# A change to a kernel

A Trainium2 kernel in Tile. Each change is traced through the code before it is run; then its result is given, and at the end why.

## The inputs

From the reference program:

~~~python
D_MODEL = 1024
BATCH = 1
SEQ = 256
DEPTH = 2
PLE_DIM = 256
HEAD_DIM = 64
DIFF_HEADS = 4
DIFF_QK = 2 * HEAD_DIM
DIFF_V = 2 * HEAD_DIM
FOX_HEADS = 4
FOX_DIM = HEAD_DIM
RET_HEADS = 4
RET_DIM = HEAD_DIM
WA = DIFF_HEADS * DIFF_V
WB = FOX_HEADS * FOX_DIM
WC = RET_HEADS * RET_DIM
MIX_WIDTH = WA + WB + WC
IN_SIZES = (DIFF_HEADS * DIFF_QK, DIFF_HEADS * DIFF_QK, WA, WB, WB, WB, FOX_HEADS, WC, WC, WC, WC)
IN_COLS = sum(IN_SIZES)
Q_BLOCK = 128
RET_CHUNK = 128
RET_THETA = 10000.0
D_FF_DENSE = 2816
N_EXPERTS = 8
TOP_K = 2
D_FF_EXPERT = 3584
N_DENSE = (DEPTH + 1) // 2
N_MOE = DEPTH // 2
EPS = 1e-6
NEG_INF = -1e30
kernel_name = "hymba_diff_fox_retnet_moe_trunk"
_drawn_inputs = setup_inputs
def setup_inputs(seed: int = 0) -> dict:
    key = jax.random.key(seed)
    ks = jax.random.split(key, 26)
    f32 = jnp.float32
    def nrm(k, shape, scale):
        return jax.random.normal(k, shape, f32) * scale
    def gain(k, shape):
        return 1.0 + 0.05 * jax.random.normal(k, shape, f32)
    return {
        "x": nrm(ks[0], (BATCH, SEQ, D_MODEL), 1.0),
        "p": nrm(ks[1], (DEPTH, BATCH, SEQ, PLE_DIM), 1.0),
        "norm_mix": gain(ks[2], (DEPTH, D_MODEL)),
        "w_in": nrm(ks[3], (DEPTH, D_MODEL, IN_COLS), D_MODEL ** -0.5),
        "b_forget": 3.0 + 0.5 * jax.random.normal(ks[4], (DEPTH, FOX_HEADS), f32),
        "lambda_q1": nrm(ks[5], (DEPTH, HEAD_DIM), 0.1),
        "lambda_k1": nrm(ks[6], (DEPTH, HEAD_DIM), 0.1),
        "lambda_q2": nrm(ks[7], (DEPTH, HEAD_DIM), 0.1),
        "lambda_k2": nrm(ks[8], (DEPTH, HEAD_DIM), 0.1),
        "diff_subln": gain(ks[9], (DEPTH, DIFF_V)),
        "ret_gn": gain(ks[10], (DEPTH, WC)),
        "w_out": nrm(ks[11], (DEPTH, MIX_WIDTH, D_MODEL), MIX_WIDTH ** -0.5),
        "norm_ffn": gain(ks[12], (DEPTH, D_MODEL)),
        "dense_w_gate": nrm(ks[13], (N_DENSE, D_MODEL, D_FF_DENSE), D_MODEL ** -0.5),
        "dense_w_up": nrm(ks[14], (N_DENSE, D_MODEL, D_FF_DENSE), D_MODEL ** -0.5),
        "dense_w_down": nrm(ks[15], (N_DENSE, D_FF_DENSE, D_MODEL), D_FF_DENSE ** -0.5),
        "router": nrm(ks[16], (N_MOE, D_MODEL, N_EXPERTS), D_MODEL ** -0.5),
        "moe_w_gate": nrm(ks[17], (N_MOE, N_EXPERTS, D_MODEL, D_FF_EXPERT), D_MODEL ** -0.5),
        "moe_w_up": nrm(ks[18], (N_MOE, N_EXPERTS, D_MODEL, D_FF_EXPERT), D_MODEL ** -0.5),
        "moe_w_down": nrm(ks[19], (N_MOE, N_EXPERTS, D_FF_EXPERT, D_MODEL), D_FF_EXPERT ** -0.5),
        "ple_norm": gain(ks[20], (DEPTH, D_MODEL)),
        "ple_gate": nrm(ks[21], (DEPTH, D_MODEL, D_MODEL), D_MODEL ** -0.5),
        "ple_proj": nrm(ks[22], (DEPTH, PLE_DIM, D_MODEL), PLE_DIM ** -0.5),
        "final_norm": gain(ks[23], (D_MODEL,)),
    }
def setup_inputs(seed=0):
    import zlib
    import numpy as np
    out = dict(_drawn_inputs(seed))
    spreads = {}
    factors = {'ple_norm': 4.411}
    for name, (base, spread) in spreads.items():
        noise = np.random.default_rng([zlib.crc32(name.encode()), seed]).standard_normal(out[name].shape)
        drawn = base * np.exp(spread * noise) if base else spread * noise
        out[name] = __import__('jax').numpy.asarray(drawn.astype(out[name].dtype))
    for name, factor in factors.items():
        out[name] = (out[name] * factor).astype(out[name].dtype)
    return out
~~~

## The kernel

This version passes the check below. Parts that the changes do not touch are left out, as marked.

~~~python
import math
from contextlib import ExitStack, nullcontext
import numpy as np
import concourse.bass as bass
import concourse.tile as tile
from concourse import mybir
from concourse.bass import ds
from concourse._compat import with_exitstack
FT = mybir.dt.float32
FR = mybir.dt.float32r
I32 = mybir.dt.int32
AF = mybir.ActivationFunctionType
OP = mybir.AluOpType
PSUM = bass.MemoryType.PSUM
D = 1024
S = 256
NT = 2
KD = D // 128
DEPTH = 2
PLE = 256
FD = 2816
FE = 3584
NE = 8
N1 = NE - 1
CAP = 128
PCAP = 64
NPACK = 3
ORDER = (0, 6, 5, 1, 4, 3, 2)
EPS = 1e-6
NEG = -1e30
QA, KA, VA, QB, KB, VB, FB, QC, KC, VC, GC, END = 0, 512, 1024, 1536, 1792, 2048, 2304, 2308, 2564, 2820, 3076, 3332
_WIDTHS = [("ident", 128), ("mask", 384), ("tri", 128), ("cos", 256), ("sin", 256), ("decay", 4 * 256),
           ("slots", 128), ("below", 64), ("crow", 3), ("experts", 8), ("slots2", 128),
           ("base", NT * (NE - 1)), ("tok", NT)]
_AT = {}
# ... lines 36 to 39 left out
NCONST = _n
WMAX = 8 * 260
def _constants():
    c = np.zeros((128, NCONST), np.float32)
    def put(name, a):
        lo, hi = _AT[name]
        c[:, lo:hi] = np.asarray(a, np.float64).reshape(128, hi - lo)
# ... lines 47 to 57 left out
    for t in range(NT):
        for w, sc in ((0, 1.0), (1, 0.125)):
            r = slice(t * 128, (t + 1) * 128)
            cs[:, t, w, :32] = cs[:, t, w, 32:] = co[r] * sc
            sn[:, t, w, :32] = -si[r] * sc
            sn[:, t, w, 32:] = si[r] * sc
    put("cos", cs)
    put("sin", sn)
# ... lines 66 to 80 left out
    put("base", np.broadcast_to(np.tile(np.arange(NE - 1) * 128 + 1, NT), (128, NT * (NE - 1))))
# ... lines 82 to 84 left out
def hymba_trunk(ctx: ExitStack, tc: tile.TileContext, A: dict, out: bass.AP, stop=None, dump=None):
    nc = tc.nc
    V, G, ACT, PE = nc.vector, nc.gpsimd, nc.scalar, nc.tensor
    pool = lambda name, bufs=1, **k: ctx.enter_context(tc.tile_pool(name=name, bufs=bufs, **k))
    scoped = lambda name, bufs=1, side="left": tc.tile_pool(name=name, bufs=bufs, side=side, reuse_waits="tile")
# ... lines 90 to 94 left out
    def mmtile():
        return psum.tile([128, 512], FT, name="mm", tag="mm")
    def aux():
        return psum.tile([128, 512], FT, name="aux", tag="aux")
    h = cp.tile([128, NT, D], FT, name="h")
    ident = cp.tile([128, 128], FT, name="ident")
    mhalf = cp.tile([128, 8], FT, name="mhalf")
    G.memset(mhalf, -0.5)
    ones = cp.tile([128, 128], FT, name="ones")
    G.memset(ones, 1.0)
    C = {}
    def load(t, src):
        nc.sync.dma_start(t, src)
        return t
    def const(name, p):
        lo, hi = _AT[name]
        C[name] = load(p.tile([128, hi - lo], FT, name="c_" + name), A["consts"][:, lo:hi])
        return C[name]
    def bcast(row, n, p, name, **k):
        return load(p.tile([128, n], FT, name=name, **k),
                    bass.AP(tensor=row.tensor, offset=row.offset, ap=[[0, 128], [1, n]]))
    HALF = (slice(0, 512), slice(512, 1024))
    def load_x(t):
        for n in range(2):
            load(h[:, t, HALF[n]], A["x"][0, t * 128:(t + 1) * 128, HALF[n]])
    g_row = gp.tile([128, D], FT, name="gain")
# ... lines 121 to 127 left out
    class Ring:
        def __init__(self, p, raw, parts):
            self.p, self.parts = p, parts
            self.pools = [[p, raw, 0]]
        def widen(self, p, raw):
            self.pools.append([p, raw, round(raw * min(q[2] / q[1] for q in self.pools))])
        def buffer(self, at=None):
            q = min(self.pools, key=lambda q: (q[2] + 1) / q[1]) if at is None else self.pools[at]
            q[2] += 1
            return q[0].tile([128, WMAX], FT, name="raw", tag="raw", bufs=q[1])
        def fetch(self, src, nk, n, pieces=1, at=None):
            r = self.buffer(at)
            v = r[:, :nk * n].rearrange("p (k n) -> p k n", k=nk)
            w = src.rearrange("(k p) n -> p k n", p=128)
            for j in range(pieces):
                k = slice(j * nk // pieces, (j + 1) * nk // pieces)
                load(v[:, k], w[:, k])
            return v, nk, n
        def unit(self, src, nk=None, n=None, scale=None, pieces=1, halves=2, at=None):
            v, nk, n = self.fetch(src, nk, n, pieces, at) if not isinstance(src, tuple) else src
            m = nk // halves
            his, los = (self.p.tile([128, WMAX], FR, name=z, tag=z, bufs=self.parts)[:, :nk * n]
# ... lines 150 to 166 left out
    def mm(o, a, b, start, stop):
        return PE.matmul(o, a, b, start=start, stop=stop, skip_group_check=True)
# ... lines 169 to 181 left out
    def tok_mm(o, x, ks, unit, n0, n, t, start, stop):
        r = slice(t * 128, (t + 1) * 128)
        return steps(o, unit, ks, lambda w, j: w[:, j, n0:n0 + n], x, r, True, start, stop)
    def col_mm(o, x, ks, unit, c0, start, stop):
        steps(o, unit, ks, lambda w, j: w[:, j, c0:c0 + 128], x, slice(0, S), False, start, stop)
    def split(hi, lo, src):
        ins = ACT.copy(hi, src)
        V.tensor_tensor(lo, src, hi.bitcast(FT), op=OP.subtract)
        return ins
    def rsqrt_mean(ss, n, scale=1.0):
        v = small.tile([128, 8], FT, name="rs_v")
        r = small.tile([128, 8], FT, name="rs_r")
        G.tensor_scalar(v[:, :n], ss, scale, EPS, op0=OP.mult, op1=OP.add)
        G.tensor_tensor(r[:, :n], v[:, :n], mhalf[:, :n], op=OP.pow)
        return r
    sums = {}
    def squares(t, c):
        ss = small.tile([128, 1], FT, name="rms_ss", bufs=8)
        sq = work.tile([128, 512], FT, name="sq")
        ACT.activation(sq[:, :c.stop - c.start], h[:, t, c], AF.Square, accum_out=ss)
        if t in sums:
            tot = small.tile([128, 1], FT, name="rms_tot")
            G.tensor_tensor(tot, sums[t], ss, op=OP.add)
            ss = tot
        sums[t] = ss
    def add_h(t, c, a, scale=None):
        if scale is None:
            V.tensor_tensor(h[:, t, c], h[:, t, c], a, op=OP.add)
        else:
            V.scalar_tensor_tensor(h[:, t, c], a, scale, h[:, t, c], op0=OP.mult, op1=OP.add)
        squares(t, c)
    def rms_scale(t):
        return rsqrt_mean(sums.pop(t), 1, 1.0 / D)[:, :1]
    def scale_row(r, p):
        ps = aux()
        for t in range(NT):
            mm(ps[:, t * 128:(t + 1) * 128], r[t].to_broadcast([128, 128]), ident, True, True)
        row = p.tile([128, S], FT, name="scale_row", bufs=1)
        ACT.copy(row, ps[:, :S])
        return row
    def turn(src, x, t, k0=0, n=4):
        ps = aux()
        for j in range(n):
            PE.transpose(ps[:, j * 128:(j + 1) * 128], src[:, j * 128:(j + 1) * 128], ident)
        v = ps[:, :n * 128].rearrange("p (k n) -> p k n", k=n)
        r = slice(t * 128, (t + 1) * 128)
        return split(x[0][:, k0:k0 + n, r], x[1][:, k0:k0 + n, r], v)
    def gain(row):
        return bcast(row, D, gp, "gain")
    def new_x(p):
        xh = p.tile([128, KD, S], FR, name="xh", tag="xh")
        xl = p.tile([128, KD, S], FR, name="xl", tag="xl")
        return xh, xl
    def rows_turned(p, xnp, g):
        x = new_x(p)
        for t in range(NT):
            xn = xnp.tile([128, D], FT, name="xn", tag="xn")
            for n in range(2):
                V.tensor_tensor(xn[:, HALF[n]], h[:, t, HALF[n]], g[n] if isinstance(g, list) else g[:, HALF[n]],
                                op=OP.mult)
                turn(xn[:, HALF[n]], x, t, 4 * n)
        return x, [rms_scale(t) for t in range(NT)]
    KS = (4, 6, 0, 2)
    def mixer(i, ring, xp, xnp, mp, wk, first=None):
# ... lines 246 to 250 left out
        K = {}
# ... lines 252 to 268 left out
        def constants(c0):
            if c0 == QC:
                if i == 0:
                    const("tri", cp)
                K["crow"] = const("crow", mp)
                K["cos"], K["sin"] = const("cos", mp), const("sin", mp)
                K["mask"] = const("mask", mp)
                K["decay"] = const("decay", mp)
            elif c0 == VC:
                K["rgn"] = bcast(A["ret_gn"][i], 256, mp, "rgn")
                diff_lambda()
        def col_half(c0, o, half):
            u = ring.unit(win[:, c0 + half * 256:c0 + half * 256 + 256], 8, 256)
            for j in range(2):
                ps = mmtile()
                col_mm(ps[:, :S], x, range(8), u, j * 128, True, True)
                V.tensor_tensor(o[:, 2 * half + j], ps[:, :S], r_row, op=OP.mult)
        otok = [xnp.tile([128, D], FT, name="xn", tag="xn") for t in range(NT)]
        PARTS = ((0, 128, slice(0, 128), slice(0, 128)), (128, 384, slice(128, 256), slice(0, 256)))
        def scores_pair(q, k, extra=None):
            pss = [aux() for j in range(2)]
            for n, (a, b, qs, ks) in enumerate(PARTS):
                for j in range(2):
                    mm(pss[j][:, a:b], q(j)[:, qs], k(j)[:, ks], n == 0, extra is None)
            if extra is not None:
                for a, b, qs, ks in PARTS:
                    for j in range(2):
                        mm(pss[j][:, a:b], extra(j)[0][:, qs], extra(j)[1][:, ks], False, True)
            return pss
        def softmax_head(ps, s):
            nz = wk.tile([128, 384], FT, name="nz")
            nm = small.tile([128, 2], FT, name="nm")
            for j, (a, b) in enumerate(((0, 128), (128, 384))):
                V.tensor_tensor_reduce(nz[:, a:b], ps[:, a:b], K["mask"][:, a:b], scale=-0.125, scalar=3e38,
                                       op0=OP.add, op1=OP.min, accum_out=nm[:, j:j + 1])
            e = wk.tile([128, 384], FT, name="e", bufs=6)
            for j, (a, b) in enumerate(((0, 128), (128, 384))):
                ACT.activation(e[:, a:b], nz[:, a:b], AF.Exp, bias=nm[:, j:j + 1], scale=-1.0,
                               accum_out=s[:, j:j + 1])
            return e
        def turn_w(w):
            ps = aux()
            for j in range(3):
                PE.transpose(ps[:, j * 128:(j + 1) * 128], w[:, j * 128:(j + 1) * 128], ident)
            wt = wk.tile([128, 384], FT, name="wt")
            ACT.copy(wt, ps[:, :384])
            return wt
        def av(o, wt, v, c0, n):
            c = slice(c0, c0 + n)
            mm(o[:, 0], wt[:, :128], v[:, 0, c], True, True)
            mm(o[:, 1], wt[:, 128:256], v[:, 0, c], True, False)
            mm(o[:, 1], wt[:, 256:], v[:, 1, c], False, True)
        va = mp.tile([128, NT, 512], FT, name="va")
        qa = mp.tile([128, 4, S], FT, name="qa")
        ka = mp.tile([128, 4, S], FT, name="ka")
        def diff_lambda():
            lq = mp.tile([128, 4, 64], FT, name="lq")
# ... lines 326 to 330 left out
            ls = small.tile([128, 2], FT, name="ls")
            le = small.tile([128, 2], FT, name="le")
            nlam = mp.tile([128, 1], FT, name="nlam")
            lj = wk.tile([128, 64], FT, name="lj", bufs=1)
# ... lines 335 to 340 left out
        def diff_scores(p):
            s = small.tile([128, 4], FT, name="ds")
            r = [slice(64 * j, 64 * j + 64) for j in range(2)]
            pss = scores_pair(lambda j: qa[r[j], p], lambda j: ka[r[j], p])
            es = [softmax_head(pss[j], s[:, 2 * j:2 * j + 2]) for j in range(2)]
            V.reciprocal(s, s)
# ... lines 347 to 353 left out
        def diff_out(p):
# ... lines 355 to 358 left out
            ss = small.tile([128, 2], FT, name="dss")
            for t in range(NT):
                sq = wk.tile([128, 128], FT, name="sq", bufs=1)
# ... lines 362 to 366 left out
        vb = mp.tile([128, NT, 256], FT, name="vb")
        fb = mp.tile([128, NT, 4], FT, name="fb")
        qkb = mp.tile([128, 4, S], FT, name="qkb")
        def vb_evict(t, ps):
            ACT.activation(vb[:, t], ps[:, :256], AF.Copy, scale=r[t])
            V.scalar_tensor_tensor(fb[:, t], ps[:, 256:260], r[t], bf, op0=OP.mult, op1=OP.add)
        def fox_rows():
            fz = small.tile([128, NT, 4], FT, name="fz", bufs=1)
            fe = small.tile([128, NT, 4], FT, name="fe", bufs=1)
# ... lines 376 to 381 left out
            sp = wk.tile([128, 2, NT, 4, 32], FT, name="rot_a", bufs=1)
            G.memset(sp, 0.0)
            for z, sc in ((0, 8.0), (1, -8.0)):
                c = 2 - 2 * z
                V.tensor_scalar(sp[:, z, :, :, c:c + 2], fe[:, :, :, None].to_broadcast([128, NT, 4, 2]), sc, None,
                                op0=OP.mult)
            for z in range(2):
# ... lines 389 to 394 left out
                rh = wk.tile([128, S], FR, name="row_h", bufs=1)
                row = mp.tile([128, S], FR, name=f"row{z}")
                ACT.copy(rh, ps[:, :S])
                rt = wk.tile([128, S], FT, name="row_t", bufs=1)
# ... lines 399 to 401 left out
        def fox_scores(p):
            r = [slice(64 * j, 64 * j + 64) for j in range(2)]
            rr = [slice(32 * (2 * p + j), 32 * (2 * p + j) + 4) for j in range(2)]
            pss = scores_pair(lambda j: qkb[r[j], p], lambda j: qkb[r[j], 2 + p],
                              lambda j: (K["row", 0][rr[j]], K["row", 1][rr[j]]))
            for j in range(2):
                s = small.tile([128, 2], FT, name="fs", bufs=4)
                e = softmax_head(pss[j], s)
                V.reciprocal(s, s)
                K["e", 2 * p + j] = e, s
        def fox_out(hd):
            e, s = K.pop(("e", hd))
            wt = turn_w(e)
            ps = aux()
            o = ps[:, :128].rearrange("p (t n) -> p t n", t=NT)
            av(o, wt, vb, hd * 64, 64)
            for t in range(NT):
                V.tensor_scalar(otok[t][:, 512 + hd * 64:576 + hd * 64], o[:, t], s[:, t:t + 1], None, op0=OP.mult)
        qkc = mp.tile([128, 4, S], FT, name="qkc")
        vc = mp.tile([128, NT, 256], FT, name="vc")
        gc = mp.tile([128, NT, 256], FT, name="gc")
        oc = mp.tile([128, NT * 4, 64], FT, name="oc")
        def rotate(t, ps):
# ... lines 425 to 427 left out
            a = wk.tile([128, 2, 4, 64], FT, name="rot_a", bufs=1)
            b = wk.tile([128, 2, 4, 64], FT, name="rot_b", bufs=1)
# ... lines 430 to 440 left out
        def ret_scores(hd):
            dec = K["decay"].rearrange("p (h n) -> p h n", h=4)
            r = slice(64 * (hd % 2), 64 * (hd % 2) + 64)
            q, k = qkc[r, hd // 2], qkc[r, 2 + hd // 2]
            ps = aux()
            mm(ps[:, :256], k[:, :128], q, True, True)
            mm(ps[:, 256:384], k[:, 128:], q[:, 128:], True, True)
            at = wk.tile([128, 384], FT, name="at", bufs=4)
            V.tensor_tensor(at[:, :256], ps[:, :256], dec[:, hd], op=OP.mult)
            V.tensor_tensor(at[:, 256:], ps[:, 256:384], dec[:, hd, :128], op=OP.mult)
            K["at", hd] = at
        def ret_out():
# ... lines 453 to 457 left out
            mu = small.tile([128, 8], FT, name="mu", bufs=1)
# ... lines 459 to 461 left out
            sq = wk.tile([128, 2, 4, 64], FT, name="rot_b", bufs=1).rearrange("p w h d -> p (w h) d")
            ACT.activation(sq, oc, AF.Square)
            va8 = small.tile([128, 8], FT, name="va8", bufs=1)
# ... lines 465 to 470 left out
        def gc_evict(t, ps):
            ACT.activation(gc[:, t], ps[:, :256], AF.Silu, scale=r[t])
# ... lines 473 to 479 left out
        fox_scores(0)
        tok_chunks((VC, 256, lambda t, ps: V.tensor_scalar(vc[:, t], ps[:, :256], r[t], None, op0=OP.mult)))
        fox_scores(1)
        col_half(QA, qa, 0)
# ... lines 484 to 494 left out
        col_half(KA, ka, 1)
        tok_chunks((VA, 512, lambda t, ps: ACT.activation(va[:, t], ps, AF.Copy, scale=r[t])))
        diff_scores(2)
        diff_out(0)
# ... lines 499 to 502 left out
        def turn_o(k):
            for t in range(NT):
                turn(otok[t][:, k * 128:(k + 2) * 128], ox, t, k, 2)
# ... lines 506 to 515 left out
    def project_out(i, ring, ox, after=None, before=None):
# ... lines 517 to 529 left out
    def ple_turned(i, p):
        pt = p.tile([128, NT, 2 * PLE], FT, name="ptok", tag="xn")[:, :, :PLE]
        for t in range(NT):
            load(pt[:, t], A["p"][i, 0, t * 128:(t + 1) * 128, :])
        px = p.tile([128, 2, 2, S], FR, name="px", tag="xn")
        px = px[:, 0], px[:, 1]
        for t in range(NT):
            turn(pt[:, t], px, t, 0, 2)
        return px
    def ple_part(pp, px, u, t, n):
        ps = mmtile()
        last = tok_mm(ps, px, range(2), u, n * 512, 512, t, True, True)
        ACT.copy(pp[:, t, HALF[n]], ps)
        return last
    def ple_rows(pp, px, u):
        for t in range(NT):
            for n in range(2):
                ple_part(pp, px, u, t, n)
    def ple_gate(i, ring, at=None):
        g = load(small.tile([128, KD], FT, name="gcol", bufs=2), A["ple_norm"][i].rearrange("(k p) -> p k", p=128))
        w = A["ple_gate"][i]
        raws = [[ring.fetch(w[kk * 512:(kk + 1) * 512, n * 512:(n + 1) * 512], 4, 512, at=at)
                 for kk in range(2)] for n in range(2)]
        return lambda n, kk: ring.unit(raws[n][kk], scale=g[:, 4 * kk:4 * kk + 4])
    def ple(xp, pp, wk, gate, done=None):
        x = new_x(xp)
# ... lines 556 to 568 left out
        for n in range(2):
            if n > 0:
                us = [gate(n, kk) for kk in range(2)]
            for t in range(NT):
                w = 256 if done and n == t == 1 else 512
                for c0 in range(n * 512, (n + 1) * 512, w):
# ... lines 575 to 578 left out
                    sg = wk.tile([128, 512], FT, name="ple_sg")[:, :w]
# ... lines 580 to 584 left out
    def dense(ring, xp, xnp, fp, between):
# ... lines 586 to 590 left out
        NF = FD // 256
        prev = None
        def down(f, hx):
            u = ring.unit(wd[f * 256:(f + 1) * 256, :], 2, D)
            for t in range(NT):
                for n in range(2):
                    tok_mm(y[t][n], hx, range(2), u, n * 512, 512, t, f == 0, f == NF - 1)
                    if f == NF - 1:
                        add_h(t, HALF[n], y[t][n], r[t])
        for f in range(NF):
# ... lines 601 to 603 left out
            hx = (fp.tile([128, 2, S], FR, name="hh"), fp.tile([128, 2, S], FR, name="hl"))
# ... lines 605 to 612 left out
            for j in range(2):
                sg = fp.tile([128, S], FT, name="sg")
# ... lines 615 to 629 left out
    def routing(ring, ep, logits, g, below, experts, base, tok, fill):
        below = below.rearrange("p (e j) -> p e j", e=NE)
        xrow = ring.buffer()[:, :NT * D].rearrange("p (t d) -> p t d", t=NT)
        lg = ep.tile([128, NT, NE], FT, name="lg", bufs=1)
        rank = ep.tile([128, NT, NE], FT, name="rank", bufs=1)
        sel = ep.tile([128, NT, NE], FT, name="sel", bufs=1)
        gate = ep.tile([128, NT, NE], FT, name="gate", bufs=1)
        slot = ep.tile([128, NT, NE], FT, name="slot", bufs=1)
        s1 = ep.tile([128, 4], FT, name="s1", bufs=1)
        rs = ep.tile([128, NT], FT, name="rs", bufs=1)
        def row(t, n):
            V.tensor_tensor(xrow[:, t, HALF[n]], h[:, t, HALF[n]], g[:, HALF[n]], op=OP.mult)
        for t in range(NT):
            l = lg[:, t]
            V.tensor_copy(l, logits[t][:, :NE])
            G.tensor_copy(rs[:, t:t + 1], rms_scale(t))
            cmp = ep.tile([128, 2, NE, NE], FT, name="cmp", bufs=2)
# ... lines 647 to 660 left out
        xd = dp.tile([S, D], FT, name="xd")
        rsd = dp.tile([S, 1], FT, name="rsd")
        listed = dp.tile([NE * 128 + S, 1], I32, name="listed")
        nobody = ep.tile([128, NE + NT], I32, name="nobody", bufs=1)
        G.memset(nobody, 0)
        G.dma_start(listed.rearrange("(p k) o -> p (k o)", p=128), nobody)
        for t in range(NT):
            G.dma_start(xd[t * 128:(t + 1) * 128, :], xrow[:, t])
            G.dma_start(rsd[t * 128:(t + 1) * 128, :], rs[:, t:t + 1])
        ps = aux()
# ... lines 671 to 679 left out
        def gates():
            for t in range(NT):
                V.tensor_scalar(lg[:, t], lg[:, t], rs[:, t:t + 1], None, op0=OP.mult)
                V.tensor_reduce(s1[:, t:t + 1], lg[:, t], axis=mybir.AxisListType.X, op=OP.max, negate=True)
                ex = ep.tile([128, NE], FT, name="ex", bufs=2)
                ACT.activation(ex, lg[:, t], AF.Exp, bias=s1[:, t:t + 1])
                V.scalar_tensor_tensor(ex, ex, 1.0, sel[:, t], op0=OP.mult, op1=OP.mult,
                                       accum_out=s1[:, 2 + t:3 + t])
                V.reciprocal(s1[:, 2 + t:3 + t], s1[:, 2 + t:3 + t])
                V.tensor_scalar(gate[:, t], ex, s1[:, 2 + t:3 + t], None, op0=OP.mult)
            in_places(gate, gate_at)
        cnt = ps[:, 2 * NE:3 * NE]
        key = ep.tile([128, NE], FT, name="key", bufs=1)
        who = ep.tile([128, N1, N1], FT, name="who", bufs=1)
        hot = ep.tile([128, N1, N1], FT, name="hot_at", bufs=1)
        place = ep.tile([128, N1], FT, name="place", bufs=1)
        who_f = ep.tile([1, N1], FT, name="who_f", bufs=1)
        who_i = ep.tile([1, N1], I32, name="who_i", bufs=1)
        slot_at = ep.tile([128, NT, N1], FT, name="slot_at", bufs=1)
        gate_at = ep.tile([128, NT, N1], FT, name="gate_at", bufs=1)
        caps = ep.tile([128, NE], FT, name="caps", bufs=1)
        cmax = ep.tile([128, 1], FT, name="cmax", bufs=1)
        cmax_i = ep.tile([1, 1], I32, name="cmax_i", bufs=1)
        sq = [128, N1, N1]
        counts = ep.tile([128, NE], FT, name="counts", bufs=1)
        code = ep.tile([128, NT, N1], FT, name="code", bufs=1)
        dest = ep.tile([128, 2, NT], FT, name="dest", bufs=1)
        none = ep.tile([128, 2, NT], FT, name="none", bufs=1)
        dest_i = ep.tile([128, 2, NT], I32, name="dest_i", bufs=1)
        tok_i = ep.tile([128, NT], I32, name="tok_i", bufs=1)
        rows_i = ep.tile([128, N1], I32, name="rows_i", bufs=1)
        V.tensor_copy(counts, cnt)
        def in_places(src, dst):
            for t in range(NT):
                V.tensor_tensor(who, hot, src[:, t, None, 1:].to_broadcast(sq), op=OP.mult)
                V.tensor_reduce(dst[:, t], who, axis=mybir.AxisListType.X, op=OP.add)
        def places():
            V.scalar_tensor_tensor(key, counts, float(NE), experts, op0=OP.mult, op1=OP.add)
            V.tensor_tensor(who, key[:, 1:, None].to_broadcast(sq), key[:, None, 1:].to_broadcast(sq), op=OP.is_gt)
            V.tensor_reduce(place, who, axis=mybir.AxisListType.X, op=OP.add)
            V.tensor_tensor(hot, place[:, None, :].to_broadcast(sq), experts[:, :N1, None].to_broadcast(sq),
                            op=OP.is_equal)
            V.tensor_tensor(who[0:1], hot[0:1], experts[0:1, None, 1:].to_broadcast([1, N1, N1]), op=OP.mult)
            V.tensor_reduce(who_f, who[0:1], axis=mybir.AxisListType.X, op=OP.add)
            V.tensor_copy(who_i, who_f)
            in_places(slot, slot_at)
            V.memset(caps[:, :1], 0.0)
            V.tensor_scalar(caps[:, 1:], place, float(NPACK), float(PCAP - CAP), op0=OP.is_lt, op1=OP.mult)
            V.tensor_tensor(key, counts, caps, op=OP.subtract)
            V.tensor_reduce(cmax, key, axis=mybir.AxisListType.X, op=OP.max)
            V.tensor_copy(cmax_i, cmax[0:1])
            list_rows()
        def list_rows():
            for c, cap in ((slice(0, NPACK), PCAP), (slice(NPACK, N1), CAP)):
                V.tensor_scalar(code[:, :, c], slot_at[:, :, c], float(cap), None, op0=OP.is_lt)
            V.scalar_tensor_tensor(code, slot_at, -0.5, code, op0=OP.is_gt, op1=OP.mult)
# ... lines 736 to 750 left out
            for p0 in range(0, 128, PCAP):
                for j in range(NPACK):
                    G.dma_start(rows_i[p0:p0 + PCAP, j:j + 1], listed[j * 128:j * 128 + PCAP, :])
        return xrow, slot, gate, rs, cmax_i, gates, places, who_i, slot_at, gate_at, caps, xd, rsd, rows_i
    def moe(ring, ep, slots, slots2, experts, routed, ready, before_end):
        xrow, slot, gate, rs, cmax_i, gates, places, who_i, slot_at, gate_at, caps, xd, rsd, rows_i = routed
        wg, wu, wd = A["moe_w_gate"][0], A["moe_w_up"][0], A["moe_w_down"][0]
        def rows(w, e, r0, n, c):
            if isinstance(e, int):
                return w[e, r0:r0 + n, c]
            return w[ds(e, 1), r0:r0 + n, c].rearrange("o r c -> (o r) c")
        todo = []
        def step():
            if todo:
                todo.pop(0)()
        class Job:
            at = None
            def __init__(self, e, col, gcol, xrow):
                self.e, self.col, self.gcol, self.xrow = e, col, gcol, xrow
                self.y = None
            def tiles(self):
                self.pe = ep.tile([128, NT, 128], FT, name="pe")
                self.pt = ep.tile([128, NT, 128], FR, name="pt")
                self.rs = ep.tile([128, 1], FT, name="rs_slot")
            def choose(self, names):
                for t in range(NT):
                    V.tensor_scalar(self.pe[:, t], names, self.col(t), None, op0=OP.is_equal)
            def gathered(self, ps, at, k, n):
                for t in range(NT):
                    mm(ps[:, at:at + n], self.xrow[:, t, k * 128:(k + 1) * 128], self.pe[:, t, :n], t == 0, t == NT - 1)
            def back(self):
                ps = aux()
                for t in range(NT):
                    PE.transpose(ps[:, t * 128:(t + 1) * 128], self.pe[:, t], ident)
                ACT.copy(self.pt, ps[:, :256].rearrange("p (t n) -> p t n", t=NT))
            def scales(self):
                ps = aux()
                for t in range(NT):
                    mm(ps[:, :1], self.pe[:, t], rs[:, t:t + 1], t == 0, t == NT - 1)
                ACT.copy(self.rs, ps[:, :1])
            def prepare(self):
                self.tiles()
                xh, xl = (ep.tile([128, KD, 128], FR, name="xgh"), ep.tile([128, KD, 128], FR, name="xgl"))
                self.x = xh, xl
                def gather(k0):
                    ps = aux()
                    for j in range(4):
                        self.gathered(ps, j * 128, k0 + j, 128)
                    split(xh[:, k0:k0 + 4], xl[:, k0:k0 + 4], ps.rearrange("p (k n) -> p k n", k=4))
                return [lambda: self.choose(slots), lambda: gather(0), lambda: gather(4), self.scales, self.back]
            def unit(self, src, nk, n, pieces=1):
                return ring.unit(src, nk, n, pieces=pieces, halves=1, at=self.at)
            def passes(self, os, x, ks, unit, start, stop):
                ks = list(ks)
                (wh,), (wl,) = unit
                for z, (w, xs) in enumerate(((wh, x), (wl, x[:1]))):
                    for n, o in enumerate(os):
                        q = [(y[:, k], w[:, j, n * 512:(n + 1) * 512]) for j, k in enumerate(ks) for y in xs]
                        for i, (a, b) in enumerate(q):
                            mm(o, a, b, start and z == i == 0, stop and z == 1 and i == len(q) - 1)
            def up(self, part, c0, n):
                w = (wg, wu)[part]
                ps = [mmtile() for z in range(n // 512)]
                nk = 2048 // n
                for k in range(0, KD, nk):
                    u = (ready.pop(0) if ready else
                         self.unit(rows(w, self.e(), k * 128, nk * 128, slice(c0, c0 + n)), nk, n))
                    self.passes(ps, self.x, range(k, k + nk), u, k == 0, k == KD - nk)
                    step()
                return ps
            def gate_out(self, ps, n):
                self.sg = ep.tile([128, 1024], FT, name="sg", bufs=1)
                for z in range(n // 512):
                    ACT.activation(self.sg[:, HALF[z]], ps[z], AF.Silu, scale=self.rs)
            def up_out(self, ps, n):
                for z in range(n // 512):
                    V.scalar_tensor_tensor(self.sg[:, HALF[z]], ps[z], self.rs, self.sg[:, HALF[z]], op0=OP.mult,
                                           op1=OP.mult)
                return self.sg
            def turn(self, sg, n):
                ps = [aux() for z in range(n // 512)]
                for j in range(n // 128):
                    PE.transpose(ps[j // 4][:, j % 4 * 128:j % 4 * 128 + 128], sg[:, j * 128:(j + 1) * 128], ident)
                return ps
            def hidden(self, ps, n):
                hx = (ep.tile([128, 8, 128], FR, name="hxh", bufs=1), ep.tile([128, 8, 128], FR, name="hxl", bufs=1))
                for z in range(n // 512):
                    k = slice(4 * z, 4 * z + 4)
                    split(hx[0][:, k], hx[1][:, k], ps[z].rearrange("p (k n) -> p k n", k=4))
                return hx
            def down_units(self, c0, n, pieces):
                return [self.unit(rows(wd, self.e(), r, 256, slice(0, D)), 2, D, pieces)
                        for r in range(c0, c0 + n, 256)]
            def down(self, c0, hx, us):
                if c0 == 0:
                    self.y = [aux() for n in range(2)]
                for i, u in enumerate(us):
                    self.passes(self.y, hx, range(2 * i, 2 * i + 2), u, c0 == i == 0,
                           c0 + (i + 1) * 256 == FE)
                if c0 + len(us) * 256 == FE:
                    self.scatter()
            def scatter(self):
                yx = (ep.tile([128, D], FR, name="yxh", tag="hxh", bufs=1),
                      ep.tile([128, D], FR, name="yxl", tag="hxl", bufs=1))
                for n in range(2):
                    split(yx[0][:, HALF[n]], yx[1][:, HALF[n]], self.y[n])
                def add(t, n):
                    ps = aux()
                    for z in range(2):
                        mm(ps, self.pt[:, t], yx[z][:, HALF[n]], z == 0, z == 1)
                    V.scalar_tensor_tensor(h[:, t, HALF[n]], ps, self.gcol(t), h[:, t, HALF[n]], op0=OP.mult,
                                           op1=OP.add)
                for t in range(NT):
                    for n in range(2):
                        todo.append(lambda t=t, n=n: add(t, n))
        class Late(Job):
            at = 0
        class Listed(Job):
            names, n = slots, 128
            def __init__(self, j):
                super().__init__(lambda: es[j], lambda t: slot_at[:, t, j:j + 1], lambda t: gate_at[:, t, j:j + 1], None)
                self.j = j
            def fetch(self):
                self.tiles()
                self.xg = gp.tile([128, D], FT, name="gain")
                for n, o, src in ((self.n, self.xg, xd), (128, self.rs, rsd)):
                    G.indirect_dma_start(o[:n], None, src[:, :],
                                         bass.IndirectOffsetOnAxis(ap=rows_i[:n, self.j:self.j + 1], axis=0))
            def turned(self, ps, at, k):
                PE.transpose(ps[:, at:at + self.n], self.xg[:self.n, k * 128:(k + 1) * 128], ident[:self.n, :self.n])
            def prepare(self):
                xh, xl = (ep.tile([128, KD, 128], FR, name="xgh"), ep.tile([128, KD, 128], FR, name="xgl"))
                self.x = xh, xl
                def turn(k0):
                    ps = aux()
                    for j in range(4):
                        self.turned(ps, j * 128, k0 + j)
                    split(xh[:, k0:k0 + 4], xl[:, k0:k0 + 4], ps.rearrange("p (k n) -> p k n", k=4))
                return [lambda: self.choose(self.names), lambda: turn(0), lambda: turn(4), self.back]
        class Halves(Listed):
            names, n = slots2, PCAP
            def prepare(self):
                self.x = ep.tile([128, KD, PCAP], FT, name="xgp", tag="xgh")
                def turn():
                    ps = aux()
                    for k in range(KD):
                        self.turned(ps, k * PCAP, k)
                    ACT.copy(self.x, ps.rearrange("p (k n) -> p k n", k=KD))
                return [lambda: self.choose(self.names), turn, self.back]
            def unit(self, src, nk, n, pieces=1):
                return self.early.pop(0) if self.early else ring.fetch(src, nk, n, pieces)[0]
            early = ()
            def begin(self, n):
                self.early = [ring.fetch(rows((wg, wu)[i % 2], self.e(), i // 2 * 256, 256, slice(0, 1024)), 2, 1024,
                                         at=1)[0] for i in range(n)]
            def passes(self, os, x, ks, w, start, stop):
                for n, o in enumerate(os):
                    for j, k in enumerate(ks):
                        r = slice(j % 2 * PCAP, (j % 2 + 1) * PCAP)
                        mm(o[r], x[:, k], w[:, j, n * 512:(n + 1) * 512], start and j < 2, stop and j >= len(ks) - 2)
            def up(self, part, c0, n):
                if part == 0:
                    self.out = [mmtile() for z in range(n // 512)]
                nk = 2048 // n
                for k in range(part * KD // 2, (part + 1) * KD // 2, nk):
                    c = slice(c0, c0 + n)
                    us = [self.unit(rows(w, self.e(), k * 128, nk * 128, c), nk, n) for w in (wg, wu)]
                    for z, o in enumerate(self.out):
                        for j in range(nk):
                            for q, w in enumerate(us):
                                mm(o[q * PCAP:(q + 1) * PCAP], self.x[:, k + j], w[:, j, HALF[z]], k + j == 0,
                                   k + j == KD - 1)
                    step()
                    step()
                return self.out
            def gate_out(self, ps, n):
                pass
            def up_out(self, ps, n):
                sg = ep.tile([128, 1024], FT, name="sg", bufs=1)
                for z in range(n // 512):
                    if z == 0:
                        V.tensor_scalar(sg[:, HALF[z]], ps[z], self.rs, None, op0=OP.mult)
                    else:
                        ACT.activation(sg[:, HALF[z]], ps[z], AF.Copy, scale=self.rs)
                return sg
            def hidden(self, ps, n):
                hx = ep.tile([128, 8, PCAP], FT, name="hxp", tag="hxh", bufs=1)
                vs = [p.rearrange("p (k n) -> p k n", k=4) for p in ps]
                for z, v in enumerate(vs):
                    ACT.activation(hx[:, 4 * z:4 * z + 4], v[:, :, :PCAP], AF.Silu)
                for z, v in enumerate(vs):
                    k = slice(4 * z, 4 * z + 4)
                    V.tensor_tensor(hx[:, k], hx[:, k], v[:, :, PCAP:], op=OP.mult)
                return hx
        CUTS = [(c, min(1024, FE - c)) for c in range(0, FE, 1024)]
        def run(jobs, between=None, ready=False, later=()):
            if not ready:
                steps = jobs[0].prepare()
                for s in steps[:-1]:
                    s()
                todo.append(steps[-1])
            if between:
                between()
            line = [*jobs, *later]
            cuts = [(job, i) for job in range(len(jobs)) for i in range(len(CUTS))]
            back = None
            for cut in cuts + [None]:
                if cut:
                    job, (c0, n) = jobs[cut[0]], CUTS[cut[1]]
                    pg = job.up(0, c0, n)
                if back:
                    pt = back[0].turn(back[3], back[2])
                if cut:
                    pu = job.up(1, c0, n)
                    with tc.issue_after(ring.split[0].ins):
                        job.gate_out(pg, n)
                if back:
                    with tc.issue_after(ring.split[0].ins), tc.issue_after(ring.split[1].ins):
                        hx = back[0].hidden(pt, back[2])
                    us = back[0].down_units(back[1], back[2], 1 if cut else 2)
                if cut:
                    with tc.issue_after(ring.split[1].ins) if cut != cuts[-1] else nullcontext():
                        side = job.up_out(pu, n)
                if back:
                    back[0].down(back[1], hx, us)
                if cut:
                    back = (job, c0, n, side)
                    if cut[1] == 1 and cut[0] + 1 < len(line):
                        todo.extend(line[cut[0] + 1].prepare())
                        if cut[0] + 2 < len(line):
                            todo.append(line[cut[0] + 2].fetch)
            while todo:
                step()
        ei = ep.tile([128, 1], FT, name="ei", bufs=1)
        hot = ep.tile([128, NE], FT, name="hot", bufs=1)
        se = ep.tile([128, NT, 2], FT, name="se", bufs=1)
        def overflow():
            V.memset(ei, 0.0)
            n_max = nc.values_load(cmax_i[0:1, 0:1], min_val=0, max_val=S + CAP - PCAP)
            with tc.If(n_max > CAP):
                xrow = ring.buffer(2)[:, :NT * D].rearrange("p (t d) -> p t d", t=NT)
                for t in range(NT):
                    load(xrow[:, t], xd[t * 128:(t + 1) * 128, :])
                for t in range(NT):
                    V.tensor_tensor(slot[:, t], slot[:, t], caps, op=OP.subtract)
                with tc.For_i(0, NE, 1) as e:
                    V.tensor_scalar(hot, experts, ei, None, op0=OP.is_equal)
                    V.tensor_scalar(ei, ei, 1.0, None, op0=OP.add)
                    for t in range(NT):
                        for z, src in ((0, slot), (1, gate)):
                            hj = ep.tile([128, NE], FT, name="hj", bufs=2)
                            V.scalar_tensor_tensor(hj, hot, 1.0, src[:, t], op0=OP.mult, op1=OP.mult,
                                                   accum_out=se[:, t, z:z + 1])
                    for s0 in range(CAP, S + CAP - PCAP, 128):
                        sc = ep.tile([128, NT], FT, name="sc", bufs=2)
                        V.tensor_scalar(sc, se[:, :, 0], float(-s0), None, op0=OP.add)
                        pass
        es = {}
        def know():
            places()
            jobs[1].fetch()
            for j in ORDER:
                es[j] = nc.values_load(who_i[0:1, j:j + 1], engines=(mybir.EngineType.SP,), min_val=1,
                                       max_val=NE - 1)
        def between():
            todo.append(know)
            todo.append(gates)
        jobs = ([Job(lambda: 0, lambda t: slot[:, t, 0:1], lambda t: gate[:, t, 0:1], xrow)]
                + [(Halves if j < NPACK else Listed)(j) for j in ORDER])
        run(jobs[:1], between, later=jobs[1:2])
        jobs[1].begin(7)
        halves = ring.split
        overflow()
        ring.split = halves
        run(jobs[1:], jobs[2].fetch, ready=True)
        before_end()
    def store():
        for t in range(NT):
            nc.sync.dma_start(out[0, t * 128:(t + 1) * 128, :], h[:, t])
    ring = Ring(pool("ring"), 4, 3)
    stack = ctx.enter_context(ExitStack())
    load_x(1)
    first = ring.fetch(A["w_in"][0][:, VB:VB + 260], 8, 260, 2)
    for t in range(NT):
        for n in range(2):
            squares(t, HALF[n])
    def scaled_router():
        g = gain(A["norm_ffn"][1])
        rt = load(cp.tile([128, KD, NE], FT, name="router"), A["router"][0].rearrange("(k p) e -> p k e", p=128))
        gc = load(small.tile([128, KD], FT, name="gcol", bufs=2), A["norm_ffn"][1].rearrange("(k p) -> p k", p=128))
        V.tensor_tensor(rt, rt, gc[:, :, None].to_broadcast([128, KD, NE]), op=OP.mult)
        return g, rt
    with scoped("xt", 2, "right") as xp, scoped("xn", 2, "right") as xnp:
        with scoped("mix0") as mp, scoped("mixw0", 2) as wk:
            ox = mixer(0, ring, xp, xnp, mp, wk, first)
            project_out(0, ring, ox)
        if stop == "mix0":
            return store()
        with scoped("ffn", 2) as fp, scoped("ple0") as pl:
            pp = pl.tile([128, NT, D], FT, name="pp")
            dense(ring, xp, xnp, fp, lambda: ple_rows(pp, ple_turned(0, xnp), ring.unit(A["ple_proj"][0], 2, D)))
            gate = ple_gate(0, ring)
            if stop == "ffn0":
                return store()
            ple(xp, pp, fp, gate)
            if stop == "ple0":
                return store()
        with scoped("mix1") as mp, scoped("mixw1", 2) as wk:
            ox = mixer(1, ring, xp, xnp, mp, wk)
            hT = g1 = rg = None
            def prepare_route():
                nonlocal hT, g1, rg
                hT = xp.tile([128, KD, S], FT, name="hT", tag="xh")
                g1, rg = scaled_router()
            logits = [None, None]
            def turn_h(t, n):
                ps = aux()
                for j in range(4):
                    k = 4 * n + j
                    PE.transpose(ps[:, j * 128:(j + 1) * 128], h[:, t, k * 128:(k + 1) * 128], ident)
                r = slice(t * 128, (t + 1) * 128)
                return ACT.copy(hT[:, 4 * n:4 * n + 4, r], ps.rearrange("p (k n) -> p k n", k=4))
            def score(t, n):
                if n == 0:
                    logits[t] = aux()
                for k in range(4 * n, 4 * n + 4):
                    mm(logits[t][:, :NE], hT[:, k, t * 128:(t + 1) * 128], rg[:, k], k == 0, k == KD - 1)
            def after(t, n):
                if (t, n) != (1, 1):
                    turn_h(t, n)
                if (t, n) == (1, 0):
                    score(0, 0)
                    score(0, 1)
            project_out(1, ring, ox, after, prepare_route)
        if stop == "mix1":
            return store()
        rp = stack.enter_context(scoped("ringB"))
        pl = stack.enter_context(scoped("ple1"))
        ring.widen(rp, 7)
        slots, below, experts, slots2, base, tok = [
            const(n, pl) for n in ("slots", "below", "experts", "slots2", "base", "tok")]
        pp = pl.tile([128, NT, D], FT, name="pp")
        with tc.high_priority(60):
            px = ple_turned(1, xnp)
        unit = ring.unit(A["ple_proj"][1], 2, D)
        first = ring.unit(A["moe_w_gate"][0, 0, :256, :1024], 2, 1024, halves=1)
        with tc.issue_after(ple_part(pp, px, unit, 0, 0).ins):
            turned = turn_h(1, 1)
            score(1, 0)
            score(1, 1)
        def fill():
            ple_part(pp, px, unit, 0, 1)
            ple_part(pp, px, unit, 1, 0)
            ple_part(pp, px, unit, 1, 1)
        routed = routing(ring, pl, logits, g1, below, experts, base, tok, fill)
    gates = []
    with scoped("moe", 2, "right") as ep, scoped("ringC", 1, "right") as rc:
        ring.widen(rc, 1)
        moe(ring, ep, slots, slots2, experts, routed, [first], lambda: gates.append(ple_gate(1, ring, 1)))
    if stop == "moe":
        return store()
    with scoped("xt1", 1, "right") as xp, scoped("xn1", 2, "right") as xnp:
        g = gain(A["final_norm"])
        o = [xnp.tile([128, D], FT, name="xn", tag="xn") for t in range(NT)]
        def finish(t, n):
            if n == 0:
                V.tensor_tensor(o[t][:, HALF[0]], h[:, t, HALF[0]], g[:, HALF[0]], op=OP.mult)
                return
            r = rms_scale(t)
            ACT.activation(o[t][:, HALF[0]], o[t][:, HALF[0]], AF.Copy, scale=r)
            V.scalar_tensor_tensor(o[t][:, HALF[1]], h[:, t, HALF[1]], r, g[:, HALF[1]], op0=OP.mult,
                                   op1=OP.mult)
            for z in range(2):
                nc.sync.dma_start(out[0, t * 128:(t + 1) * 128, HALF[z]], o[t][:, HALF[z]])
        ple(xp, pp, xnp, gates[0], finish)
    stack.close()
_INS = ['x', 'p', 'norm_mix', 'w_in', 'b_forget', 'lambda_q1', 'lambda_k1', 'lambda_q2', 'lambda_k2', 'diff_subln',
        'ret_gn', 'w_out', 'norm_ffn', 'dense_w_gate', 'dense_w_up', 'dense_w_down', 'router', 'moe_w_gate',
        'moe_w_up', 'moe_w_down', 'ple_norm', 'ple_gate', 'ple_proj', 'final_norm']
_OUTS = [((1, S, D), 'float32')]
def kernel(**inputs):
    import concourse.bacc as _bacc
    from concourse.bass_utils import run_bass_kernel_spmd as _run
    nc = _bacc.Bacc("TRN2", target_bir_lowering=False, num_devices=1)
    arrays, aps = {}, {}
    for name in _INS + ["consts"]:
        a = _constants() if name == "consts" else np.ascontiguousarray(inputs[name])
        arrays[f"in_{name}_dram"] = a
        aps[name] = nc.dram_tensor(f"in_{name}_dram", a.shape, mybir.dt.from_np(a.dtype), kind="ExternalInput").ap()
    shape, dtype = _OUTS[0]
    o = nc.dram_tensor("out_0_dram", shape, mybir.dt.from_np(np.dtype(dtype)), kind="ExternalOutput").ap()
    with tile.TileContext(nc) as tc:
        hymba_trunk(tc, aps, o)
    r = _run(nc, [arrays], core_ids=[0])
    return r.results[0]["out_0_dram"]
~~~

## The check

Each version is built for the chip and then run in the instruction-level simulator with its race detector on. The run must end, and the outputs must be finite and agree with the reference within bounds. A version can fail by a data race, a semaphore race, a deadlock, NaN or inf, wrong values, a read of memory that it has not written, or a refusal by the build. The simulator fills memory that was never written with NaN and refuses most reads of bytes that still belong to an earlier tile. Tile gives a tile its slot at its first write; tiles of one tag take their slots in the order in which the code first writes them, while other ready work may be reordered; a deadlock over slots is found when the kernel is built.

## Change 1, to the kernel above

~~~diff
--- before.py
+++ after.py
@@ -1004,7 +1004,7 @@
                     for s0 in range(CAP, S + CAP - PCAP, 128):
                         sc = ep.tile([128, NT], FT, name="sc", bufs=2)
                         V.tensor_scalar(sc, se[:, :, 0], float(-s0), None, op0=OP.add)
-                        pass
+                        if s0 == CAP: run([Late(lambda: e, lambda t: sc[:, t:t + 1], lambda t: se[:, t, 1:2], xrow)])
         es = {}
         def know():
             places()
~~~

### Trace

1. The diff has one hunk. Inside `for s0 in range(CAP, S + CAP - PCAP, 128)` the `pass` becomes `if s0 == CAP: run([Late(lambda: e, ...)])`. Touched: ep tags pe, pt, rs_slot, xgh, xgl, sg, hxh, hxl; ring pool 0 (`at = 0`); PSUM tags mm and aux; the `xrow` of `ring.buffer(2)`; `h`; `todo`; `ring.split`.

2. Loop trips: the range is (128, 320, 128), so s0 = 128 and 256, and only the first runs a job. Is the second window ever needed? Names 0..127 minus the offset cover slots 128..255. Expert 0 and the large places have caps 0, and 256 tokens end at slot 255 (`slot_at, -0.5 ... is_gt` shows slots from 0). Places below 3 gain 64 through `slot - caps`. At least five of the seven experts hold as much as place 2 or more, with 512 picks in all, so such a count is at most 102, giving slot 165. Window 256 is empty, so the guard loses nothing.

3. Names: `Late`, `run`, `e`, `sc`, `se`, `xrow` are all bound before the call. `choose` reads `self.col(t)`, that is `sc`, in `prepare`, which `run` executes at once because `ready` is False. The later rebinding of `sc` at s0 = 256 follows. `gcol` reads `se` inside `add`, which `while todo: step()` drains before `run` returns. `se` is rewritten only in the next trip, past the loop's back edge.

4. Is `todo` empty on entry? `run(jobs[:1], ...)` ends with the same drain, and `begin(7)` adds nothing. So `know`, `gates` and `jobs[1].prepare()` are finished, and no foreign step lands in the loop body. With `later=()` `line` has length 1, so `cut[0] + 1 < len(line)` is false.

5. Data read: `xrow` is loaded from `xd`, both halves, ahead of the loop. `gathered` multiplies it by `pe`, both FT, as job 0 does. `scales` takes `rs`, a bufs=1 tile from routing. `up` calls `rows(w, self.e(), ...)`: `e` is no int, so the `ds(e, 1)` slice is used, the same form as the listed jobs, on `nc.sync`. `ready` was emptied by job 0's first `ready.pop(0)`.

6. Slots in ep (2 per tag): job 0 has finished, jobs[1] holds one pe, pt, rs_slot and xgh until its own run. Late takes the other one. Could `jobs[2].fetch` then wait for ever? Its rs_slot may take Late's, released after the block; even waiting for jobs[1]'s would only hold the gather, and jobs[1]'s matmuls need nothing from jobs[2]. hxh, hxl and sg have one buffer, used cut after cut exactly by job 0's sequence. No deadlock, and no tag grows, since every shape is one that `Job` already uses.

7. Ring: `begin(7)` holds all seven raw buffers `at=1` across the overflow. Does Late ask for one? `Job.unit` passes `at=self.at`, which is 0, so only the four-buffer pool is used, and `xrow` occupies pool 2. Late fetches 8+8+8+4 = 28 for up and 14 for down: 42 counts on pool 0. Later unguided fetches therefore lean on pools 1 and 2 for about 84 fetches. That cuts prefetch depth; a DMA then waits for the earlier readers of its buffer, which do not depend on it.

8. Order edges: `tc.issue_after(ring.split[0].ins)` needs a split in the same body. Late's first `up` goes through `ring.unit` before the first use. The body of `unit` is partly left out, but job 0 used the same route. Afterwards `ring.split = halves` restores the outer instructions, which matters because `Halves.unit` uses `ring.fetch` and sets no split of its own.

9. PSUM: jobs[1] holds no bank across the block (its `turn` and `back` were copied out by ACT). Late needs two y banks, two for `turn`, and mm banks, the peak job 0 already had. Accumulation groups open with start on a fresh tile. In `scatter`, VectorE reads one PSUM input and writes `h` in SBUF, which is legal: the Trainium skill allows one tensor input from PSUM. Each `add` touches its own half of `h`, with Tile ordering repeats.

10. Weighing: the block runs only when `n_max > CAP`; it then adds the rows beyond capacity once, with their gate. The riskiest access is the weight fetch during held early buffers, closed by `at = 0`. The forecast is that the build finds slots, and the outputs agree.

Verdict before the run: it passes the check (chance of passing: 88 in 100).

### Result

The version passed the check.

## Why change 1 passed

A near version deadlocked:

~~~text
DeadlockException: Deadlock detected!
Tile gain_8377 (needed by I-8380, InstDMACopy from kernel.py::877) is waiting for a slot of tag 'gain' (without tag= or offset=, a tile's tag is its name) of pool 'gains' (bufs=1); all of that tag's slots are held by gain_8156.
Tile xgh_6338 (needed by I-6305, BassTileConditionalBlock from kernel.py::990) is waiting for a slot of tag 'xgh' (without tag= or offset=, a tile's tag is its name) of pool 'moe' (bufs=2); only 1 of that tag's slots is held (by xgp_5792), but this control-flow block can't start until as many are free as its body uses.
[cut]
~~~

From that version to this one:

~~~diff
--- before.py
+++ after.py
@@ -989,5 +989,5 @@
             n_max = nc.values_load(cmax_i[0:1, 0:1], min_val=0, max_val=S + CAP - PCAP)
             with tc.If(n_max > CAP):
-                xrow = ring.buffer(1)[:, :NT * D].rearrange("p (t d) -> p t d", t=NT)
+                xrow = ring.buffer(2)[:, :NT * D].rearrange("p (t d) -> p t d", t=NT)
                 for t in range(NT):
                     load(xrow[:, t], xd[t * 128:(t + 1) * 128, :])
@@ -1005,5 +1005,5 @@
                         sc = ep.tile([128, NT], FT, name="sc", bufs=2)
                         V.tensor_scalar(sc, se[:, :, 0], float(-s0), None, op0=OP.add)
-                        run([Late(lambda: e, lambda t: sc[:, t:t + 1], lambda t: se[:, t, 1:2], xrow)])
+                        if s0 == CAP: run([Late(lambda: e, lambda t: sc[:, t:t + 1], lambda t: se[:, t, 1:2], xrow)])
         es = {}
         def know():
@@ -1019,5 +1019,5 @@
                 + [(Halves if j < NPACK else Listed)(j) for j in ORDER])
         run(jobs[:1], between, later=jobs[1:2])
-        jobs[1].begin(3)
+        jobs[1].begin(7)
         halves = ring.split
         overflow()
~~~

`run` sits inside the Python loop `for s0 in range(CAP, S + CAP - PCAP, 128)`, whose values are 128 and 256. The guard `if s0 == CAP:` lets only 128 through, so the block's body makes one `Late` job and one tile of tag `xgh`.

That tag has two slots (`scoped("moe", 2, "right")`). One is held across the block by `jobs[1]`, a `Halves`. Its `xgp` tile, `tag="xgh"`, was filled before `overflow()` and is read only in `run(jobs[1:], ...)`. One held plus one used makes two.

Without the guard there were two `run` calls, hence two `Late` jobs with an `xgh` tile each. The message shows it: `xgh_6338`, needed by the conditional block, finds one slot held by `xgp_5792`, and the block "can't start until as many are free as its body uses". Two are needed and one is free. The holder's readers stand behind the block, so neither moves. The rule comes from the message; the counts come from the code.

The `gain` wait is likely a consequence, since both its tiles carry ids far above the block's 6305.

Skipping 256 loses no row. Only places below 3 shift by 64, and the third smallest of seven counts is at most 512/5, that is 102, so the last such slot is 165. Unshifted slots end at 255.

On a chip. No chip run of this version is shown, and a pass in the simulator leaves that open.

The trace in hindsight. Step 6 decided it: `jobs[1]` holds one `xgh` and "Late takes the other one". It did not use the rule that the block needs all its slots before it starts, and step 2 used the guard only to count rows.

False steps:
- Step 6, "holds one pe": `back` is the last reader of `pe`, and step 4 has it drained before the block.
- Step 7, "about 84": 42 on four buffers is a ratio of 10.5, so 73.5 + 10.5 = 84. The seven from `begin` and the one `xrow` are already counted, leaving about 76 if the pools start level.
- Step 10 named the weight fetch as riskiest; the near run broke on `xgh`.

Step 8 rests on the left-out `unit`, step 9 on the left-out PSUM pools. The result settles the deadlock doubt.

To carry over. When a job is emitted inside a conditional block, count for each tag the slots its unrolled body uses (its tiles, but no more than `bufs`: here `hxh`, with one buffer, passes although the body makes several), add those held across the block by work that runs after it, and compare with `bufs`.
